# A change to a kernel

A Trainium2 kernel in Tile for eight cores. Each change is traced through the code before it is run; then its result is given, and at the end why.

## The inputs

From the reference program:

~~~python
D_MODEL = 1024
BATCH = 1
SEQ = 1024
DEPTH = 1
HEAD_DIM = 64
ATTN_HEADS = 8
ATTN_KV_HEADS = 2
ATTN_GROUP = ATTN_HEADS // ATTN_KV_HEADS
WINDOW = 128
ATTN_WIDTH = ATTN_HEADS * HEAD_DIM
ATTN_KV_WIDTH = ATTN_KV_HEADS * HEAD_DIM
RET_HEADS = 4
RET_HEAD_DIM = 128
RET_WIDTH = RET_HEADS * RET_HEAD_DIM
RET_CHUNK = 128
PEER_HEADS = 8
PEER_N_KEYS = 128
PEER_N_EXPERTS = PEER_N_KEYS * PEER_N_KEYS
PEER_QUERY_DIM = 256
PEER_HALF_DIM = PEER_QUERY_DIM // 2
PEER_TOPK = 16
PEER_BLOCK = 128
DEEPNORM_ALPHA = (2 * DEPTH) ** 0.25
DEEPNORM_BETA = (8 * DEPTH) ** -0.25
LN_EPS = 1e-5
GN_EPS = 1e-5
IN_SPLITS = (ATTN_WIDTH, ATTN_KV_WIDTH, ATTN_KV_WIDTH, RET_WIDTH, RET_WIDTH, RET_WIDTH, RET_WIDTH, D_MODEL, D_MODEL)
IN_WIDTH = sum(IN_SPLITS)
V_COLUMN_GROUPS = (2, 5)
kernel_name = "hybrid_swa_retention_peer_deepnorm"
_drawn_inputs = setup_float32
def setup_float32(seed: int = 0) -> dict:
    key = jax.random.key(0)
    ks = jax.random.split(key, 16)
    f32 = jnp.float32
    def normal(k, shape, scale):
        return jax.random.normal(k, shape, f32) * scale
    col_scale = np.concatenate([np.full((w,), DEEPNORM_BETA if i in V_COLUMN_GROUPS else 1.0, np.float32)
                                for i, w in enumerate(IN_SPLITS)])
    return {
        "x": normal(ks[0], (BATCH, SEQ, D_MODEL), 1.0),
        "w_in": normal(ks[1], (DEPTH, D_MODEL, IN_WIDTH), D_MODEL ** -0.5) * jnp.asarray(col_scale),
        "attn_sinks": normal(ks[2], (DEPTH, ATTN_HEADS), 0.5),
        "ret_gn_gain": 1.0 + normal(ks[3], (DEPTH, RET_WIDTH), 0.02),
        "w_attn_branch": normal(ks[4], (DEPTH, ATTN_WIDTH, D_MODEL), DEEPNORM_BETA * ATTN_WIDTH ** -0.5),
        "w_ret_branch": normal(ks[5], (DEPTH, RET_WIDTH, D_MODEL), DEEPNORM_BETA * RET_WIDTH ** -0.5),
        "w_out": normal(ks[6], (DEPTH, D_MODEL, D_MODEL), DEEPNORM_BETA * D_MODEL ** -0.5),
        "ln_mix_gain": 1.0 + normal(ks[7], (DEPTH, D_MODEL), 0.02),
        "ln_mix_bias": normal(ks[8], (DEPTH, D_MODEL), 0.02),
        "w_peer_query": normal(ks[9], (DEPTH, D_MODEL, PEER_HEADS * PEER_QUERY_DIM), D_MODEL ** -0.5),
        "peer_sub_keys": normal(ks[10], (DEPTH, 2, PEER_N_KEYS, PEER_HALF_DIM), PEER_HALF_DIM ** -0.5),
        "peer_down": normal(ks[11], (DEPTH, PEER_N_EXPERTS, D_MODEL), D_MODEL ** -0.5),
        "peer_up": normal(ks[12], (DEPTH, PEER_N_EXPERTS, D_MODEL), DEEPNORM_BETA),
        "ln_ffn_gain": 1.0 + normal(ks[13], (DEPTH, D_MODEL), 0.02),
        "ln_ffn_bias": normal(ks[14], (DEPTH, D_MODEL), 0.02),
    }
def setup_float32(seed=0):
    import zlib
    import numpy as np
    out = dict(_drawn_inputs(seed))
    spreads = {}
    factors = {'attn_sinks': 4.683, 'ret_gn_gain': 5.16, 'ln_ffn_gain': 2.741, 'ln_ffn_bias': 2.873}
    for name, (base, spread) in spreads.items():
        noise = np.random.default_rng([zlib.crc32(name.encode()), seed]).standard_normal(out[name].shape)
        drawn = base * np.exp(spread * noise) if base else spread * noise
        out[name] = __import__('jax').numpy.asarray(drawn.astype(out[name].dtype))
    for name, factor in factors.items():
        out[name] = (out[name] * factor).astype(out[name].dtype)
    return out
def setup_inputs():
    return {k: jnp.asarray(v).astype(jnp.bfloat16) for k, v in setup_float32(0).items()}
~~~

## The kernel

This version passes the check below.

~~~python
import contextlib
import ml_dtypes
import numpy as np
import concourse.bass as bass
import concourse.tile as tile
from concourse import mybir
AF = mybir.ActivationFunctionType
ALU = mybir.AluOpType
AX = mybir.AxisListType
BF = mybir.dt.bfloat16
FH = mybir.dt.float16
F32 = mybir.dt.float32
U32 = mybir.dt.uint32
GRP = [list(range(8))]
ALPHA = 2.0 ** 0.25
EPS = 1e-5
def input_shard_spec():
    return {}
def _tables():
    h = np.arange(4, dtype=np.float64)
    lg = np.log1p(-(2.0 ** (-5.0 - h)))
    pos = np.arange(128, dtype=np.float64)
    diff = pos[None, :] - pos[:, None]
    dec = np.where(diff >= 0, np.exp(np.maximum(diff, 0)[None] * lg[:, None, None]), 0.0)
    decT = dec.transpose(1, 0, 2)
    kd = np.exp((127.0 - pos)[:, None] * lg[None, :])
    kd = np.repeat(kd[:, :, None], 128, axis=2)
    qd = np.exp((pos + 1.0)[None, :] * lg[:, None])
    qd = np.broadcast_to(qd[None], (128, 4, 128))
    tab = np.stack([decT, kd, qd], axis=1).astype(np.float16)
    w = np.zeros((8, 128, 28), np.float32)
    for c in range(8):
        for m in range(c):
            w[c, :, m * 4:m * 4 + 4] = np.exp(128.0 * (c - 1 - m) * lg)[None, :]
    dist = (np.arange(128)[:, None] + 128) - np.arange(256)[None, :]
    ok = (dist >= 0) & (dist < 128)
    nd = np.zeros((8, 128, 256), np.float32)
    for c in range(8):
        v = ok & ((np.arange(256)[None, :] >= 128) | (c > 0))
        nd[c] = np.where(v, -dist, -1e30)
    blk = (np.arange(128)[:, None] // 8 == np.arange(128)[None, :] // 8).astype(np.float32) / 1024.0
    sel = np.zeros((128, 24), np.float16)
    p = np.arange(128)
    sel[p, p // 16] = 1.0
    sel[p, 8 + p % 16] = 1.0
    return tab, w, nd.astype(ml_dtypes.bfloat16), blk, sel
def kernel(tc, ins, outs):
    nc = tc.nc
    out = outs[0]
    tab_np, w_np, nd_np, blk_np, sel_np = _tables()
    t_tab = nc.inline_tensor(tab_np, name="t_tab")
    t_w = nc.inline_tensor(w_np.astype(np.float16), name="t_w")
    t_nd = nc.inline_tensor(nd_np, name="t_nd")
    t_blk = nc.inline_tensor(blk_np, name="t_blk")
    t_sel = nc.inline_tensor(sel_np, name="t_sel")
    t_id = nc.inline_tensor(np.eye(128).astype(ml_dtypes.bfloat16), name="t_id")
    t_idh = nc.inline_tensor(np.eye(128).astype(np.float16), name="t_idh")
    io_np = np.broadcast_to(np.arange(128)[:, None], (128, 16)).astype(np.float16).reshape(1, 2048)
    t_io = nc.inline_tensor(io_np.copy(), name="t_io")
    NH = 3
    NS = 2
    NC = 8 - NH
    ND = 8 - NS
    x_d = ins["x"]
    win = ins["w_in"][0].rearrange("(k p) n -> p k n", p=128)
    pid = nc.sync.partition_id()
    prev = (pid + 7) % 8
    V, S, G, T, D = nc.vector, nc.scalar, nc.gpsimd, nc.tensor, nc.sync
    with tc.sbuf_pool(name="c", bufs=1) as gp, \
         tc.tile_pool(name="dr", bufs=1, space=bass.MemoryType.DRAM) as dp, \
         tc.psum_pool(name="pq", bufs=1) as pq, \
         tc.manual_schedule(), contextlib.ExitStack() as es:
        es1 = contextlib.ExitStack()
        cp = es1.enter_context(tc.sbuf_pool(name="p1", bufs=1))
        def ps(dt=F32, shape=(128, 512)):
            return pq.tile(list(shape), dt, name="ps", tag="ps", bufs=7)
        ident = gp.tile([128, 128], BF, name="ident")
        S.dma_start(out=ident[:], in_=t_id[:, :])
        xall = cp.tile([128, 8, 1024], BF, name="xall", tag="w16")
        D.dma_start(out=xall[:, 0, :], in_=x_d[0, 0:128, :])
        winA = cp.tile([128, 8, 352], BF, name="winA", tag="winA")
        D.dma_start(out=winA[:], in_=win[:, :, bass.ds(pid * 352, 352)])
        for b in range(1, 8):
            D.dma_start(out=xall[:, b, :], in_=x_d[0, b * 128:(b + 1) * 128, :])
        xp = cp.tile([128, 1024], BF, name="xp", tag="xp")
        D.dma_start(out=xp[:], in_=x_d[0, bass.ds(prev * 128, 128), :])
        wkv = cp.tile([128, 8, 256], BF, name="wkv", tag="wkv")
        D.dma_start(out=wkv[:], in_=win[:, :, 512:768])
        winB = cp.tile([128, 8, 256], BF, name="winB", tag="wB")
        D.dma_start(out=winB[:], in_=win[:, :, bass.ds(pid * 256 + 2816, 256)])
        identh = gp.tile([128, 128], FH, name="identh")
        D.dma_start(out=identh[:], in_=t_idh[:, :])
        tab3 = cp.tile([128, 3, 512], FH, name="tab3")
        D.dma_start(out=tab3[:], in_=t_tab[:, :, :, :].rearrange("p a h t -> p a (h t)"))
        nd = cp.tile([128, 256], BF, name="nd")
        D.dma_start(out=nd[:], in_=t_nd[bass.ds(pid, 1), :, :].rearrange("a p f -> (a p) f"))
        wts = cp.tile([128, 7, 4], FH, name="wts")
        D.dma_start(out=wts[:].rearrange("p m h -> p (m h)"), in_=t_w[bass.ds(pid, 1), :, :].rearrange("a p f -> (a p) f"))
        sink = cp.tile([128, 8], BF, name="sink")
        D.dma_start(out=sink[:], in_=ins["attn_sinks"][0:1, :].to_broadcast([128, 8]))
        gng = cp.tile([128, 512], BF, name="gng")
        D.dma_start(out=gng[:], in_=ins["ret_gn_gain"][0:1, :].to_broadcast([128, 512]))
        xc = cp.tile([128, 1024], BF, name="xc")
        D.dma_start(out=xc[:], in_=x_d[0, bass.ds(pid * 128, 128), :])
        lgr = cp.tile([16, 128], BF, name="lgr")
        D.dma_start(out=lgr[0:8, :], in_=ins["ln_mix_gain"][0].rearrange("(k p) -> k p", p=128))
        D.dma_start(out=lgr[8:16, :], in_=ins["ln_mix_bias"][0].rearrange("(k p) -> k p", p=128))
        sub = cp.tile([128, 2, 128], BF, name="sub")
        D.dma_start(out=sub[:], in_=ins["peer_sub_keys"][0].rearrange("a n d -> n a d"))
        wab = cp.tile([128, 4, 1024], BF, name="wab")
        D.dma_start(out=wab[:], in_=ins["w_attn_branch"][0].rearrange("(k p) n -> p k n", p=128))
        mhalf = gp.tile([128, 8], F32, name="mhalf")
        V.memset(mhalf[:], -0.5)
        hsA = cp.tile([128, 8, 352], FH, name="hsA", tag="hsA")
        hsB = cp.tile([128, 8, 256], FH, name="hsB")
        hA = cp.tile([128, 8, 352], FH, name="hA")
        hB = cp.tile([128, 8, 256], FH, name="hB")
        ckv = cp.tile([128, 512], BF, name="ckv")
        ckva = cp.tile([128, 8, 512], BF, name="ckva")
        x1T = gp.tile([128, 8, 128], FH, name="x1T")
        x1A = gp.tile([128, 8, 8, 128], FH, name="x1A")
        with tc.collective(replica_groups=GRP, shared_outs=[hA[:], hB[:], ckva[:], x1A[:]], sems=4) as cc:
            xT = cp.tile([128, 8, 1024], BF, name="xT", tag="xT16")
            def tx(b):
                pt = ps(BF, (128, 8, 128))
                for k in range(8):
                    T.transpose(pt[:, k, :], xall[:, b, k * 128:(k + 1) * 128], ident[:])
                V.tensor_copy(xT[:, :, b * 128:(b + 1) * 128], pt[:])
            def mm_b(b, eng):
                p = ps()
                for k in range(8):
                    T.matmul(p[:, :256], xT[:, k, b * 128:(b + 1) * 128], winB[:, k, :], start=(k == 0), stop=(k == 7))
                eng(hsB[:, b, :], p[:, :256])
            tx(0)
            for b in range(8):
                if b < 7:
                    tx(b + 1)
                p = ps()
                for k in range(8):
                    T.matmul(p[:, :352], xT[:, k, b * 128:(b + 1) * 128], winA[:, k, :], start=(k == 0), stop=(k == 7))
                S.copy(hsA[:, b, :], p[:, :352])
            cc.remote_dma_broadcast_einops(hA[:], hsA[:], remote_sem=cc.sems[0], rearrange="R p S x -> S p R x")
            cc.wait_inc(cc.sems[0], 16, acquire=[hA[:]])
            fa = hA[:].rearrange("p r c -> p (r c)")
            fb = hB[:].rearrange("p r c -> p (r c)")
            wrb = cp.tile([128, 4, 1024], BF, name="wrb")
            S.copy(wrb[0:1, 0, 0:1], hsA[0:1, 7, 0:1])
            for h in range(2):
                D.dma_start(out=wrb[:, h * 2:h * 2 + 2, :],
                            in_=ins["w_ret_branch"][0].rearrange("(k p) n -> p k n", p=128)[:, h * 2:h * 2 + 2, :])
            idS = cp.tile([128, 8, 128], BF, name="idS")
            for h in range(8):
                V.tensor_scalar(idS[:, h, :], ident[:], 2.0 ** (-(h + 1)), None, op0=ALU.mult)
            nsk = cp.tile([128, 8], F32, name="nsk")
            V.tensor_scalar(nsk[:], sink[:], -1.0, None, op0=ALU.mult)
            xpT = cp.tile([128, 8, 128], BF, name="xpT")
            pt = ps(BF, (128, 8, 128))
            for k in range(8):
                T.transpose(pt[:, k, :], xp[:, k * 128:(k + 1) * 128], ident[:])
            V.tensor_copy(xpT[:], pt[:])
            mm_b(0, V.tensor_copy)
            kaT = cp.tile([128, 256], FH, name="kaT")
            vp = cp.tile([128, 128], FH, name="vp")
            p = ps()
            for k in range(8):
                T.matmul(p[:, 0:128], wkv[:, k, 0:128], xpT[:, k, :], start=(k == 0), stop=(k == 7))
            for k in range(8):
                T.matmul(p[:, 128:256], xpT[:, k, :], wkv[:, k, 128:256], start=(k == 0), stop=(k == 7))
            S.copy(kaT[:, 0:128], p[:, 0:128])
            S.copy(vp[:], p[:, 128:256])
            pt = ps(BF, (128, 8, 128))
            T.transpose(pt[:, 0, 0:16], lgr[:], ident[0:16, 0:16])
            for a in range(2):
                T.transpose(pt[:, 1 + a, :], sub[:, a, :], ident[:])
            lgc = cp.tile([128, 16], F32, name="lgc")
            skT = gp.tile([128, 2, 128], BF, name="skT")
            S.copy(lgc[:], pt[:, 0, 0:16])
            S.copy(skT[:], pt[:, 1:3, :])
            mm_b(1, V.tensor_copy)
            qv = cp.tile([128, 4, 2, 64], FH, name="qv")
            V.tensor_copy(qv[:], fa[:, 0:512].rearrange("p (g m d) -> p m g d", g=2, m=4))
            kdec = cp.tile([128, 512], FH, name="kdec")
            V.tensor_tensor(kdec[:], fa[:, 1280:1792], tab3[:, 1, :], op=ALU.mult)
            vr = fa[:, 1792:2304]
            pt = ps(FH, (128, 8, 128))
            for m in range(4):
                T.transpose(pt[:, m, :], qv[:, m].rearrange("p g d -> p (g d)"), identh[:])
            T.transpose(pt[:, 4, :], fa[:, 512:640], identh[:])
            qaT = cp.tile([128, 4, 128], FH, name="qaT")
            S.mul(qaT[:], pt[:, 0:4, :], 0.125)
            V.tensor_copy(kaT[:, 128:256], pt[:, 4, :])
            pc = ps()
            for h in range(4):
                T.matmul(pc[:, h * 128:(h + 1) * 128], kdec[:, h * 128:(h + 1) * 128], vr[:, h * 128:(h + 1) * 128], start=True, stop=True)
            V.tensor_copy(ckv[:].rearrange("p (e h) -> p h e", h=4), pc[:].rearrange("p (h e) -> p h e", h=4))
            cc.remote_dma_broadcast_einops(ckva[:], ckv[:], remote_sem=cc.sems[2], repeat="R p f -> S p R f")
            cc.wait_inc(cc.sems[2], 16, acquire=[ckva[:]])
            wo = cp.tile([128, 8, 1024], BF, name="wo", tag="w16")
            wov = ins["w_out"][0].rearrange("(k p) n -> p k n", p=128)
            V.tensor_copy(wo[0:1, 0, 0:1], ckv[0:1, 0:1])
            for h in range(4):
                D.dma_start(out=wo[:, h * 2:h * 2 + 2, :], in_=wov[:, h * 2:h * 2 + 2, :])
            wq = [gp.tile([128, 2, 2048], BF, name="wq%d" % q, tag="w8%d" % q) for q in range(4)]
            for k in range(2):
                D.dma_start(out=wq[k // 2][:, k % 2, :], in_=ins["w_peer_query"][0, k * 128:(k + 1) * 128, :])
            ptr = ps(FH, (128, 8, 128))
            for h in range(4):
                T.transpose(ptr[:, h, :], fa[:, 768 + h * 128:768 + (h + 1) * 128], identh[:])
            for h in range(4):
                T.transpose(ptr[:, 4 + h, :], fa[:, 1280 + h * 128:1280 + (h + 1) * 128], identh[:])
            qrT = cp.tile([128, 4, 128], FH, name="qrT")
            V.tensor_scalar(qrT[:], ptr[:, 0:4, :], 128.0 ** -0.5, None, op0=ALU.mult)
            krT = cp.tile([128, 4, 128], FH, name="krT")
            S.copy(krT[:], ptr[:, 4:8, :])
            mm_b(2, V.tensor_copy)
            mx = cp.tile([128, 8], F32, name="mx")
            nmx = cp.tile([128, 8], F32, name="nmx")
            pr = cp.tile([128, 8, 256], FH, name="pr", tag="pr")
            sums = cp.tile([128, 8], F32, name="sums")
            psc = []
            for hp in range(4):
                g = hp // 2
                p = ps()
                for j in range(2):
                    hd = hp * 2 + j
                    T.matmul(p[:, j * 256:(j + 1) * 256], idS[:, hd, :], nd[:], start=True, stop=False)
                    T.matmul(p[:, j * 256:(j + 1) * 256], qaT[g * 64:(g + 1) * 64, hd % 4, :],
                             kaT[g * 64:(g + 1) * 64, :], start=False, stop=True)
                psc.append(p)
            for hp in range(4):
                h2 = slice(hp * 2, hp * 2 + 2)
                V.tensor_reduce(mx[:, h2], psc[hp][:].rearrange("p (a s) -> p a s", a=2), axis=AX.X, op=ALU.max)
                V.scalar_tensor_tensor(nmx[:, h2], mx[:, h2], -1.0, nsk[:, h2], op0=ALU.mult, op1=ALU.min)
                for j in range(2):
                    hd = hp * 2 + j
                    S.activation(pr[:, hd, :], psc[hp][:, j * 256:(j + 1) * 256], AF.Exp, bias=nmx[:, hd:hd + 1],
                                 accum_out=sums[:, hd:hd + 1])
            tg = cp.tile([128, 512], FH, name="tg")
            S.activation(tg[:], fa[:, 2304:2816], AF.Tanh, scale=0.5)
            qrD = cp.tile([128, 4, 128], FH, name="qrD")
            V.tensor_tensor(qrD[:].rearrange("p h t -> p (h t)"), qrT[:].rearrange("p h t -> p (h t)"), tab3[:, 2, :], op=ALU.mult)
            pS = ps()
            for h in range(4):
                T.matmul(pS[:, h * 128:(h + 1) * 128], krT[:, h, :], qrT[:, h, :], start=True, stop=True)
            rP = cp.tile([128, 4, 128], FH, name="rP")
            V.tensor_tensor(rP[:].rearrange("p h t -> p (h t)"), pS[:], tab3[:, 0, :], op=ALU.mult)
            ckv4 = ckva[:].rearrange("p m (e h) -> p m e h", h=4)
            V.tensor_tensor(ckv4[:, 0:7], ckv4[:, 0:7], wts[:].unsqueeze(2).to_broadcast([128, 7, 128, 4]), op=ALU.mult)
            mm_b(3, V.tensor_copy)
            mm_b(4, S.copy)
            prT = cp.tile([128, 16, 128], FH, name="prT", tag="winA")
            pav = ps()
            for q4 in range(2):
                p = ps(FH, (128, 8, 128))
                for j in range(8):
                    hd, s = (q4 * 8 + j) // 2, j % 2
                    T.transpose(p[:, j, :], pr[:, hd, s * 128:(s + 1) * 128], identh[:])
                V.tensor_copy(prT[:, q4 * 8:(q4 + 1) * 8, :], p[:])
                mm_b(5 + q4, S.copy)
            mm_b(7, S.copy)
            cc.remote_dma_broadcast_einops(hB[:], hsB[:], remote_sem=cc.sems[1], rearrange="R p S x -> S p R x")
            cc.wait_inc(cc.sems[1], 16, acquire=[hB[:]])
            S.copy(wq[1][0:1, 0, 0:1], hsB[0:1, 7, 0:1])
            for k in range(2, 8):
                D.dma_start(out=wq[k // 2][:, k % 2, :], in_=ins["w_peer_query"][0, k * 128:(k + 1) * 128, :])
            lng = cp.tile([128, 1024], BF, name="lng")
            D.dma_start(out=lng[:], in_=ins["ln_mix_gain"][0:1, :].to_broadcast([128, 1024]))
            lnb = cp.tile([128, 1024], BF, name="lnb")
            D.dma_start(out=lnb[:], in_=ins["ln_mix_bias"][0:1, :].to_broadcast([128, 1024]))
            dsrc = ins["peer_down"][0].rearrange("(i j) d -> j i d", j=128)
            dst0 = cp.tile([128, 4, 1024], BF, name="dst0", tag="xT16")
            for q in range(2):
                D.dma_start(out=dst0[:, q * 2:q * 2 + 2, :], in_=dsrc[:, bass.ds(pid * 16 + q * 2, 2), :])
            for hd in range(8):
                kv = hd // 4
                for s in range(2):
                    va = vp[:, kv * 64:(kv + 1) * 64] if s == 0 else fa[:, 640 + kv * 64:640 + (kv + 1) * 64]
                    T.matmul(pav[:, hd * 64:(hd + 1) * 64], prT[:, hd * 2 + s, :], va, start=(s == 0), stop=(s == 1))
            esk = cp.tile([128, 8], F32, name="esk")
            V.tensor_tensor(esk[:], nmx[:], nsk[:], op=ALU.subtract)
            S.activation(esk[:], esk[:], AF.Exp)
            V.tensor_tensor(sums[:], sums[:], esk[:], op=ALU.add)
            rsum = cp.tile([128, 8], F32, name="rsum")
            V.reciprocal(rsum[:], sums[:])
            attn = cp.tile([128, 8, 64], FH, name="attn")
            V.tensor_tensor(attn[:], pav[:].rearrange("p (h d) -> p h d", h=8),
                            rsum[:].unsqueeze(2).to_broadcast([128, 8, 64]), op=ALU.mult)
            gsil = cp.tile([128, 512], F32, name="gsil")
            V.scalar_tensor_tensor(gsil[:], tg[:], 1.0, fa[:, 2304:2816], op0=ALU.add, op1=ALU.mult)
            V.scalar_tensor_tensor(gsil[:], gsil[:], 0.5, gng[:], op0=ALU.mult, op1=ALU.mult)
            pro = ps()
            for h in range(4):
                hs = slice(h * 128, (h + 1) * 128)
                T.matmul(pro[:, hs], rP[:, h, :], vr[:, hs], start=True, stop=False)
                for m in range(7):
                    T.matmul(pro[:, hs], qrD[:, h, :], ckv4[:, m, :, h], start=False, stop=(m == 6))
            aT = cp.tile([128, 8, 128], FH, name="aT")
            af = attn[:].rearrange("p h d -> p (h d)")
            pt = ps(FH, (128, 8, 128))
            for c in range(4):
                T.transpose(pt[:, c, :], af[:, c * 128:(c + 1) * 128], identh[:])
            S.mul(aT[:, 0:4, :], pt[:, 0:4, :], 0.5)
            st = cp.tile([128, 4, 6], F32, name="st")
            mv = cp.tile([128, 4, 2], F32, name="mv")
            for h in range(4):
                V.bn_stats(st[:, h, :], pro[:, h * 128:(h + 1) * 128])
            for h in range(4):
                V.bn_aggr(mv[:, h, :], st[:, h, :])
            rstd = cp.tile([128, 4], F32, name="rstd")
            V.tensor_scalar(rstd[:], mv[:, :, 1], EPS, None, op0=ALU.add)
            G.tensor_tensor(rstd[:], rstd[:], mhalf[:, 0:4], op=ALU.pow)
            th = cp.tile([128, 2, 1024], FH, name="th", tag="pr")
            tab = cp.tile([128, 2, 1024], FH, name="tab", tag="hsA")
            ta, tb = tab[:, 0, :], tab[:, 1, :]
            for hf in range(2):
                S.activation(tab[:, :, hf * 512:(hf + 1) * 512],
                             fb.rearrange("p (a f) -> p a f", a=2)[:, :, hf * 512:(hf + 1) * 512], AF.Tanh, scale=0.5)
            rn = cp.tile([128, 512], F32, name="rn")
            ret = cp.tile([128, 512], FH, name="ret")
            for h in range(4):
                hs = slice(h * 128, (h + 1) * 128)
                V.scalar_tensor_tensor(rn[:, hs], pro[:, hs], mv[:, h, 0:1], gsil[:, hs], op0=ALU.subtract, op1=ALU.mult)
            for h in range(4):
                hs = slice(h * 128, (h + 1) * 128)
                V.tensor_scalar(ret[:, hs], rn[:, hs], rstd[:, h:h + 1], None, op0=ALU.mult)
            pa = [ps(), ps()]
            for hf in range(2):
                for c in range(4):
                    T.matmul(pa[hf][:], aT[:, c, :], wab[:, c, hf * 512:(hf + 1) * 512], start=(c == 0), stop=(c == 3))
            pt = ps(FH, (128, 8, 128))
            for c in range(4):
                T.transpose(pt[:, c, :], ret[:, c * 128:(c + 1) * 128], identh[:])
            S.mul(aT[:, 4:8, :], pt[:, 0:4, :], 0.5)
            mg = cp.tile([128, 1024], FH, name="mg")
            mgT = cp.tile([128, 8, 128], FH, name="mgT")
            for hf in range(2):
                fs = slice(hf * 512, (hf + 1) * 512)
                V.scalar_tensor_tensor(th[:, 0, fs], ta[:, fs], 1.0, pa[hf][:], op0=ALU.add, op1=ALU.mult)
            pb = [ps(), ps()]
            for hf in range(2):
                for c in range(4):
                    T.matmul(pb[hf][:], aT[:, 4 + c, :], wrb[:, c, hf * 512:(hf + 1) * 512], start=(c == 0), stop=(c == 3))
            for hf in range(2):
                fs = slice(hf * 512, (hf + 1) * 512)
                V.scalar_tensor_tensor(th[:, 1, fs], tb[:, fs], 1.0, pb[hf][:], op0=ALU.add, op1=ALU.mult)
                V.tensor_tensor(mg[:, fs], th[:, 0, fs], th[:, 1, fs], op=ALU.add)
                p = ps(FH, (128, 8, 128))
                for c in range(4):
                    T.transpose(p[:, c, :], mg[:, (hf * 4 + c) * 128:(hf * 4 + c + 1) * 128], identh[:])
                S.copy(mgT[:, hf * 4:hf * 4 + 4, :], p[:, 0:4, :])
            pz = [ps(), ps()]
            for hf in range(2):
                for c in range(8):
                    T.matmul(pz[hf][:], mgT[:, c, :], wo[:, c, hf * 512:(hf + 1) * 512], start=(c == 0), stop=(c == 7))
            z1 = cp.tile([128, 1024], F32, name="z1", tag="wB")
            s6 = cp.tile([128, 2, 6], F32, name="s6")
            for hf in range(2):
                fs = slice(hf * 512, (hf + 1) * 512)
                V.scalar_tensor_tensor(z1[:, fs], xc[:, fs], ALPHA, pz[hf][:], op0=ALU.mult, op1=ALU.add)
                V.bn_stats(s6[:, hf, :], z1[:, fs])
            m2 = cp.tile([128, 2], F32, name="m2")
            V.bn_aggr(m2[:], s6[:])
            r1 = cp.tile([128, 1], F32, name="r1")
            V.tensor_scalar(r1[:], m2[:, 1:2], EPS, None, op0=ALU.add)
            G.tensor_tensor(r1[:], r1[:], mhalf[:, 0:1], op=ALU.pow)
            nb = cp.tile([128, 1], F32, name="nb")
            V.scalar_tensor_tensor(nb[:], m2[:, 0:1], -1.0, r1[:], op0=ALU.mult, op1=ALU.mult)
            x1n = cp.tile([128, 1024], FH, name="x1n")
            S.activation(x1n[:, 512:1024], z1[:, 512:1024], AF.Identity, scale=r1[:], bias=nb[:])
            V.tensor_scalar(x1n[:, 0:512], z1[:, 0:512], m2[:, 0:1], r1[:], op0=ALU.subtract, op1=ALU.mult)
            for o in range(2):
                p = ps(FH, (128, 8, 128))
                for c in range(4):
                    T.transpose(p[:, c, :], x1n[:, (o * 4 + c) * 128:(o * 4 + c + 1) * 128], identh[:])
                for c in range(4):
                    k = o * 4 + c
                    if c < 2 + (o == 0):
                        V.tensor_scalar(x1T[:, k, :], p[:, c, :], lgc[:, k:k + 1], lgc[:, 8 + k:9 + k], op0=ALU.mult, op1=ALU.add)
                    else:
                        S.activation(x1T[:, k, :], p[:, c, :], AF.Identity, scale=lgc[:, k:k + 1], bias=lgc[:, 8 + k:9 + k])
            cc.remote_dma_broadcast_einops(x1A[:], x1T[:], remote_sem=cc.sems[3], repeat="R p k t -> S p R k t")
            cc.wait_inc(cc.sems[3], 16, acquire=[x1A[:]])
        x1h = gp.tile([128, 1024], FH, name="x1h")
        G.tensor_tensor(x1h[:], x1n[:], lng[:], op=ALU.mult)
        G.tensor_tensor(x1h[:], x1h[:], lnb[:], op=ALU.add)
        io = gp.tile([128, 128, 16], FH, name="io")
        blk = gp.tile([128, 128], F32, name="blk")
        gb2 = gp.tile([128, 2, 128], BF, name="gb2")
        sel = gp.tile([128, 24], FH, name="sel")
        x1p = gp.tile([128, 8, 128], FH, name="x1p")
        pk3 = gp.tile([128, 3, 8, 16], FH, name="pk3")
        pT = gp.tile([128, 3, 128], FH, name="pT")
        x1d = dp.tile([128, 1024], FH, name="x1d")
        ed = dp.tile([128, 8, 16], U32, name="ed")
        gd = dp.tile([128, 8, 16], F32, name="gd")
        qT = cp.tile([128, 16, 128], FH, name="qT", tag="wkv")
        hs_ = gp.tile([128, 16, 128], F32, name="hs_", tag="hs")
        def query(h):
            p = ps()
            for j in range(2):
                for k in range(8):
                    T.matmul(p[:, j * 128:(j + 1) * 128], wq[k // 2][:, k % 2, (h * 2 + j) * 128:(h * 2 + j + 1) * 128], x1T[:, k, :],
                             start=(k == 0), stop=(k == 7))
            S.copy(qT[:, h * 2:h * 2 + 2, :], p[:, 0:256].rearrange("p (a t) -> p a t", a=2))
        def score(h):
            p = ps()
            for j in range(2):
                T.matmul(p[:, j * 128:(j + 1) * 128], qT[:, h * 2 + j, :], skT[:, j, :], start=True, stop=True)
            S.copy(hs_[:, h * 2:h * 2 + 2, :], p[:, 0:256].rearrange("p (a t) -> p a t", a=2))
        query(0)
        for h in range(1, 8):
            query(h)
            score(h - 1)
        score(7)
        dwT = [gp.tile([128, 4, 8, 128], BF, name="dwT%d" % q, tag="w8%d" % q) for q in range(4)]
        def trans(i, src):
            p = ps(BF, (128, 8, 128))
            for k in range(8):
                T.transpose(p[:, k, :], src[:, k * 128:(k + 1) * 128], ident[:])
            S.copy(dwT[i // 4][:, i % 4, :, :], p[:])
        for i in range(4):
            trans(i, dst0[:, i, :])
        es1.close()
        p2 = es.enter_context(tc.sbuf_pool(name="p2", bufs=1, reuse_waits="tile"))
        act = p2.tile([128, 16, NC, 128], FH, name="act")
        uw = p2.tile([128, 16, 1024], BF, name="uw")
        grv = [p2.tile([128, 8, 256], FH, name="grv%d" % c) for c in range(ND)]
        yrv = [p2.tile([128, 8, 128], BF, name="yrv%d" % c, tag="yrv", bufs=ND) for c in range(ND)]
        orw = [p2.tile([128, 8, 128], BF, name="orv%d" % c) for c in range(ND, 8)]
        orv = [t[:, :, 0:128].bitcast(BF) for t in grv] + [t[:] for t in orw]
        es3 = contextlib.ExitStack()
        p3 = es3.enter_context(tc.sbuf_pool(name="p3", bufs=1, reuse_waits="tile"))
        dst = []
        def load_down(q):
            t = p3.tile([128, 2, 1024], BF, name="dst%d" % q, tag="dst", bufs=3)
            D.dma_start(out=t[:], in_=dsrc[:, bass.ds(pid * 16 + 4 + q * 2, 2), :])
            dst.append(t)
        for q in range(3):
            load_down(q)
        def down(i):
            for hf in range(2):
                p = ps()
                for k in range(8):
                    T.matmul(p[:, 0:64 * NC], dwT[i // 4][:, i % 4, k, :], x1A[:, hf * 4:(hf + 1) * 4, k, 0:16 * NC],
                             start=(k == 0), stop=(k == 7))
                S.activation(act[:, i].rearrange("p c (r t) -> p r c t", r=8)[:, hf * 4:hf * 4 + 4],
                             p[:, 0:64 * NC].rearrange("p (r c t) -> p r c t", r=4, c=NC), AF.Gelu)
        hv = p3.tile([128, 16, 16], F32, name="hv")
        hi = p3.tile([128, 16, 16], U32, name="hi")
        def top16(rows, vals, idxs):
            for r, v in zip(rows, vals):
                V.max(v[:, 0:8], r)
            for r, v, x in zip(rows, vals, idxs):
                V.max_index(x[:, 0:8], v[:, 0:8], r)
            for r, v in zip(rows, vals):
                V.match_replace(r, v[:, 0:8], r, -3e38)
            for r, v in zip(rows, vals):
                V.max(v[:, 8:16], r)
            for r, v, x in zip(rows, vals, idxs):
                V.max_index(x[:, 8:16], v[:, 8:16], r)
        for sg in range(0, 16, 2):
            top16([hs_[:, sg + u, :] for u in range(2)], [hv[:, sg + u, :] for u in range(2)], [hi[:, sg + u, :] for u in range(2)])
        cand = p3.tile([128, 8, 112], F32, name="cand")
        hv4 = hv[:].rearrange("p (h a) s -> p h a s", a=2)
        V.tensor_tensor(cand[:, :, 0:64].rearrange("p h (a b) -> p h a b", a=4),
                        hv4[:, :, 0, 0:4].unsqueeze(3).to_broadcast([128, 8, 4, 16]),
                        hv4[:, :, 1, :].unsqueeze(2).to_broadcast([128, 8, 4, 16]), op=ALU.add)
        V.tensor_tensor(cand[:, :, 64:112].rearrange("p h (a b) -> p h a b", a=12),
                        hv4[:, :, 0, 4:16].unsqueeze(3).to_broadcast([128, 8, 12, 4]),
                        hv4[:, :, 1, 0:4].unsqueeze(2).to_broadcast([128, 8, 12, 4]), op=ALU.add)
        D.dma_start(out=x1d[:], in_=x1h[:])
        D.dma_start(out=x1p[:], in_=x1d[:].flatten().rearrange("(c p f) -> p c f", c=8, p=128))
        D.dma_start(out=io[:].rearrange("p a b -> p (a b)"), in_=t_io[0:1, :].to_broadcast([128, 2048]))
        D.dma_start(out=sel[:], in_=t_sel[:, :])
        D.dma_start(out=blk[:], in_=t_blk[:, :])
        for a, nm in ((0, "ln_ffn_gain"), (1, "ln_ffn_bias")):
            D.dma_start(out=gb2[:, a, :], in_=ins[nm][0].rearrange("(q f) -> q f", q=8).unsqueeze(0).to_broadcast([16, 8, 128]))
        def step(i):
            if i < 6:
                trans(4 + 2 * i, dst[i][:, 0, :])
                trans(5 + 2 * i, dst[i][:, 1, :])
                if i + 3 < 6:
                    load_down(i + 3)
            down(i)
        for i in range(3):
            step(i)
        usrc = ins["peer_up"][0].rearrange("(i j) d -> j i d", j=128)[:, bass.ds(pid * 16, 16), :]
        for b4 in range(4):
            D.dma_start(out=uw[:, b4 * 4:(b4 + 1) * 4, :], in_=usrc[:, b4 * 4:(b4 + 1) * 4, :])
        step(3)
        hie = gp.tile([128, 16, 16, 16], FH, name="hie", tag="hs")
        for a in range(2):
            S.copy(hie[:, a * 8:a * 8 + 8], hi[:].rearrange("p (h a) s -> p a h s", a=2)[:, a].unsqueeze(3).to_broadcast([128, 8, 16, 16]))
        tv = p3.tile([128, 8, 16], F32, name="tv")
        ti = p3.tile([128, 8, 16], U32, name="ti")
        for h in range(0, 8, 2):
            top16([cand[:, h + u, :] for u in range(2)], [tv[:, h + u, :] for u in range(2)], [ti[:, h + u, :] for u in range(2)])
        gt = p3.tile([128, 8, 16], F32, name="gt")
        V.tensor_tensor(gt[:], tv[:], tv[:, :, 0:1].to_broadcast([128, 8, 16]), op=ALU.subtract)
        step(4)
        S.activation(gt[:], gt[:], AF.Exp)
        step(5)
        step(6)
        ab = p3.tile([128, 4, 128], U32, name="ab")
        tif = ti[:].rearrange("p h k -> p (h k)")
        V.tensor_scalar(ab[:, 0, :], tif, 4, None, op0=ALU.logical_shift_right)
        V.tensor_scalar(ab[:, 1, :], tif, 15, None, op0=ALU.bitwise_and)
        V.tensor_scalar(ab[:, 2, :], tif, 2, None, op0=ALU.logical_shift_right)
        V.tensor_scalar(ab[:, 3, :], tif, 3, None, op0=ALU.bitwise_and)
        abf = p3.tile([128, 4, 128], F32, name="abf")
        V.tensor_copy(abf[:], ab[:])
        lo = p3.tile([128, 128], F32, name="lo")
        V.tensor_scalar(lo[:], abf[:, 0, :], 3.5, None, op0=ALU.is_gt)
        V.scalar_tensor_tensor(abf[:, 2, :], abf[:, 2, :], -12.0, abf[:, 0, :], op0=ALU.add, op1=ALU.subtract)
        V.tensor_tensor(abf[:, 3, :], abf[:, 3, :], abf[:, 1, :], op=ALU.subtract)
        V.tensor_tensor(abf[:, 2:4, :], abf[:, 2:4, :], lo[:].unsqueeze(1).to_broadcast([128, 2, 128]), op=ALU.mult)
        abh = p3.tile([128, 2, 8, 16], FH, name="abh")
        V.tensor_tensor(abh[:].rearrange("p a h k -> p a (h k)"), abf[:, 0:2, :], abf[:, 2:4, :], op=ALU.add)
        oh = p3.tile([128, 16, 16, 16], FH, name="oh")
        V.tensor_tensor(oh[:], abh[:].rearrange("p a h k -> p (a h) k").unsqueeze(2).to_broadcast([128, 16, 16, 16]),
                        io[:, 0:16, :].unsqueeze(1).to_broadcast([128, 16, 16, 16]), op=ALU.is_equal)
        V.tensor_tensor(oh[:], oh[:], hie[:], op=ALU.mult)
        for w in (8, 4, 2):
            V.tensor_tensor(oh[:, :, 0:w, :], oh[:, :, 0:w, :], oh[:, :, w:2 * w, :], op=ALU.add)
        V.tensor_tensor(pk3[:, 0:2].rearrange("p a h k -> p (a h) k"), oh[:, :, 0, :], oh[:, :, 1, :], op=ALU.add)
        ef = p3.tile([128, 8, 16], F32, name="ef")
        V.scalar_tensor_tensor(ef[:], pk3[:, 0], 128.0, pk3[:, 1], op0=ALU.mult, op1=ALU.add)
        eu = p3.tile([128, 8, 16], U32, name="eu")
        V.tensor_copy(eu[:], ef[:])
        D.dma_start(out=ed[:], in_=eu[:])
        gs = p3.tile([128, 8], F32, name="gs")
        V.tensor_reduce(gs[:], gt[:], axis=AX.X, op=ALU.add)
        V.reciprocal(gs[:], gs[:])
        V.tensor_tensor(gt[:], gt[:], gs[:].unsqueeze(2).to_broadcast([128, 8, 16]), op=ALU.mult)
        D.dma_start(out=gd[:], in_=gt[:])
        V.tensor_copy(pk3[:, 2], gt[:])
        step(7)
        pt = ps(FH, (128, 8, 128))
        for a in range(3):
            T.transpose(pt[:, a, :], pk3[:, a].rearrange("p h k -> p (h k)"), identh[:])
        V.tensor_copy(pT[:], pt[:, 0:3, :])
        es3.close()
        p4 = es.enter_context(tc.sbuf_pool(name="p4", bufs=1, reuse_waits="tile"))
        with tc.collective(replica_groups=GRP, shared_outs=[t[:] for t in grv + yrv + orw], sems=24) as cc:
            xr, ei, gc, acc = {}, {}, {}, {}
            for c in range(NC, 8):
                cs = slice(c * 16, (c + 1) * 16)
                ei[c] = p4.tile([128, 16], U32, name="ei%d" % c)
                D.dma_start(out=ei[c][:], in_=ed[cs].rearrange("t h k -> h t k"))
                gc[c] = p4.tile([128, 16], F32, name="gc%d" % c)
                D.dma_start(out=gc[c][:], in_=gd[cs].rearrange("t h k -> h t k"))
                xr[c] = p4.tile([128, 1024], FH, name="xr%d" % c, tag="xr", bufs=2)
                D.dma_start(out=xr[c][:], in_=x1d[cs, :].unsqueeze(0).to_broadcast([8, 16, 1024]))
                acc[c] = p4.tile([128, 16], F32, name="acc%d" % c)
                V.memset(acc[c][:], 0.0)
            gbuf = {}
            ring = []
            def gather(c, k, up_row):
                t = ring.pop(0)
                G.indirect_dma_start(out=t, out_offset=None, in_=ins["peer_up" if up_row else "peer_down"][0],
                                     in_offset=bass.IndirectOffsetOnAxis(ap=ei[c][:, k:k + 1], axis=0))
                if up_row:
                    rows.append((c, k, t, slot[0]))
                else:
                    gbuf[c, k] = t
            rows = []
            wd, spb, last = {}, {}, {}
            zrow = p4.tile([1, 128], FH, name="zrow")
            V.memset(zrow[:], 0.0)
            def spread(c):
                V.tensor_tensor(gl[c][:], gl[c][:], gc[c][:], op=ALU.mult)
                wd[c] = p4.tile([128, 16, 16], FH, name="wd%d" % c)
                V.tensor_tensor(wd[c][:], gl[c][:].unsqueeze(2).to_broadcast([128, 16, 16]),
                                sel[:, 8:24].unsqueeze(1).to_broadcast([128, 16, 16]), op=ALU.mult)
            def sparse_up(c, k, t):
                if k == 0:
                    spb[c] = pq.tile([128, 512], F32, name="sp", tag="sp", bufs=1)
                    T.matmul(spb[c][:, 0:128], identh[0:1, :], zrow[:], start=True, stop=False)
                for j in range(8):
                    T.matmul(spb[c][:, j * 16:(j + 1) * 16], t[:, j * 128:(j + 1) * 128], wd[c][:, k, :],
                             start=False, stop=(k == 15 and j == 7))
                ring.append(t)
                if k == 15:
                    ysb[c] = p4.tile([128, 128], FH, name="ysb", tag="ysb", bufs=1)
                    S.copy(ysb[c][:].rearrange("p (t j) -> p j t", j=8), spb.pop(c)[:, 0:128].rearrange("p (j t) -> p j t", j=8))
                    fs[c] = max(slot[0] + 1, ND * 2)
            ysb, fs = {}, {c: 2 * c + 3 for c in range(ND)}
            def sparse(lag):
                while rows and rows[0][3] <= slot[0] - lag and rows[0][0] in wd and done[rows[0][0]] + 2 <= slot[0]:
                    c, k, t, _ = rows.pop(0)
                    sparse_up(c, k, t)
            def more(tag):
                t = gp.tile([128, 4, 1024], BF, name="gring_" + tag, tag=tag)
                ring.extend(t[:, q, :] for q in range(4))
            def dot(c, k):
                t = gbuf.pop((c, k))
                ring.append(t)
                pd = p4.tile([128, 1024], FH, name="pd", tag="pd", bufs=3)
                if k % 3 == 2 if c == NC else k % 8 == 7:
                    V.scalar_tensor_tensor(pd[:], t, 1.0, xr[c][:], op0=ALU.mult, op1=ALU.mult, accum_out=acc[c][:, k:k + 1])
                else:
                    V.tensor_tensor(pd[:], t, xr[c][:], op=ALU.mult)
                    S.activation(pd[:], pd[:], AF.Copy, accum_out=acc[c][:, k:k + 1])
            gl, Ls, pw = {}, {}, {}
            def weigh_gelu(c):
                gl[c] = p4.tile([128, 16], F32, name="gl", tag="gl", bufs=2)
                S.activation(gl[c][:], acc[c][:], AF.Gelu)
            def weigh_mask(c):
                V.tensor_tensor(gl[c][:], gl[c][:], gc[c][:], op=ALU.mult)
                Ls[c] = p4.tile([128, 8, 16], FH, name="L", tag="L", bufs=2)
                V.tensor_tensor(Ls[c][:], gl[c][:].unsqueeze(1).to_broadcast([128, 8, 16]),
                                sel[:, 0:8].unsqueeze(2).to_broadcast([128, 8, 16]), op=ALU.mult)
            def weigh_mm(c):
                pw[c] = ps()
                T.matmul(pw[c][:, 0:16], Ls.pop(c)[:].rearrange("p h k -> p (h k)"), sel[:, 8:24], start=True, stop=True)
            def weigh_put(c):
                V.tensor_copy(pT[:, 2, c * 16:(c + 1) * 16], pw.pop(c)[:, 0:16])
            AB = {}
            def onehot(c):
                A = p4.tile([128, 128, 16], FH, name="A", tag="A", bufs=2)
                B = p4.tile([128, 128, 16], FH, name="B", tag="B", bufs=2)
                ts_ = slice(c * 16, (c + 1) * 16)
                bc = lambda a: pT[:, a, ts_].unsqueeze(1).to_broadcast([128, 128, 16])
                V.tensor_tensor(A[:], io[:], bc(0), op=ALU.is_equal)
                V.tensor_tensor(A[:], A[:], bc(2), op=ALU.mult)
                V.tensor_tensor(B[:], io[:], bc(1), op=ALU.is_equal)
                AB[c] = (A, B)
            def gates(c):
                A, B = AB.pop(c)
                gs_ = p4.tile([128, 8, 16, 16], FH, name="gs_", tag="gs_", bufs=2)
                gv = gs_[:].rearrange("p r i t -> p (r i) t")
                for t4 in range(4):
                    p = ps()
                    for j in range(4):
                        t = t4 * 4 + j
                        T.matmul(p[:, j * 128:(j + 1) * 128], B[:, :, t], A[:, :, t], start=True, stop=True)
                    S.copy(gv[:, :, t4 * 4:(t4 + 1) * 4], p[:].rearrange("p (t i) -> p i t", t=4))
                cc.remote_dma_broadcast_einops(grv[c][:], gs_[:].rearrange("p r i t -> p r (i t)"),
                                               remote_sem=cc.sems[c], rearrange="R p S x -> S p R x")
                cc.wait_inc(cc.sems[c], 16, acquire=[grv[c][:]])
            def mult(c, i0=0, i1=16):
                a = act[:, i0:i1, c % NC, :].rearrange("p i (r t) -> p i r t", r=8)
                g = grv[c][:].rearrange("p r (i t) -> p i r t", i=16)[:, i0:i1]
                if c < NC:
                    V.tensor_tensor(a, a, g, op=ALU.mult)
                else:
                    S.copy(a, g)
            ups = {}
            def up(c, dh):
                if dh == 0:
                    ups[c] = p4.tile([128, 1024], BF, name="part", tag="part", bufs=2)
                p, part = ps(), ups[c]
                ds_ = slice(dh * 512, (dh + 1) * 512)
                for i in range(16):
                    T.matmul(p[:], act[:, i, c % NC, :], uw[:, i, ds_], start=(i == 0), stop=(i == 15))
                (S.copy if dh == 0 else V.tensor_copy)(part[:, ds_], p[:])
                if dh:
                    cc.remote_dma_broadcast_einops(yrv[c][:], part[:], remote_sem=cc.sems[8 + c],
                                                   rearrange="R (S t) (c f) -> S (t c) R f", sizes=dict(c=8))
                    cc.wait_inc(cc.sems[8 + c], 16, acquire=[yrv[c][:]])
            fin = {}
            def fin_sum(c):
                if c >= ND:
                    p = ps(FH, (128, 8, 128))
                    fin[c] = {"p": p[:, 0, :]}
                    T.transpose(p[:, 0, :], ysb[c][:], identh[:])
                    return
                p = ps()
                fin[c] = {"p": p[:, 0:128]}
                for r in range(8):
                    T.matmul(p[:, 0:128], ident[:], yrv[c][:, r, :], start=(r == 0), stop=(r == 7))
            def fin_z(c):
                f = fin[c]
                f["z"] = p4.tile([128, 128], F32, name="z", tag="z", bufs=2)
                sq = p4.tile([128, 128], F32, name="sq", tag="sq", bufs=1)
                f["ss"] = p4.tile([128, 2], F32, name="ss", tag="ss", bufs=2)
                V.scalar_tensor_tensor(f["z"][:], x1p[:, c, :], ALPHA, f["p"], op0=ALU.mult, op1=ALU.add,
                                       accum_out=f["ss"][:, 0:1])
                V.scalar_tensor_tensor(sq[:], f["z"][:], 1.0, f["z"][:], op0=ALU.mult, op1=ALU.mult, accum_out=f["ss"][:, 1:2])
            def fin_mean(c):
                fin[c]["pm"] = ps()
                T.matmul(fin[c]["pm"][:, 0:2], blk[:], fin[c]["ss"][:], start=True, stop=True)
            def fin_var(c):
                f = fin[c]
                f["mm"] = p4.tile([128, 2], F32, name="mm", tag="mm", bufs=2)
                V.tensor_copy(f["mm"][:], f["pm"][:, 0:2])
                f["vr"] = p4.tile([128, 1], F32, name="vr_", tag="vr_", bufs=2)
                V.scalar_tensor_tensor(f["vr"][:], f["mm"][:, 0:1], f["mm"][:, 0:1], f["mm"][:, 1:2], op0=ALU.mult, op1=ALU.subtract)
                V.tensor_scalar(f["vr"][:], f["vr"][:], -1.0, EPS, op0=ALU.mult, op1=ALU.add)
                G.tensor_tensor(f["vr"][:], f["vr"][:], mhalf[:, 0:1], op=ALU.pow)
            def fin_out(c):
                f = fin.pop(c)
                z = f["z"]
                V.tensor_scalar(z[:], z[:], f["mm"][:, 0:1], f["vr"][:], op0=ALU.subtract, op1=ALU.mult)
                V.tensor_tensor(z[:], z[:], gb2[:, 0, :], op=ALU.mult)
                ob = p4.tile([128, 128], BF, name="ob", tag="ob", bufs=2)
                V.tensor_tensor(ob[:], z[:], gb2[:, 1, :], op=ALU.add)
                cc.remote_dma_broadcast_einops(orv[c], ob[:], remote_sem=cc.sems[16 + c], repeat="R p f -> S p R f")
                cc.wait_inc(cc.sems[16 + c], 16, acquire=[orv[c]])
                D.dma_start(out=out[0].flatten().rearrange("(r c p f) -> c p r f", r=8, c=8, p=128)[c], in_=orv[c])
            todo = [(c, k) for c in range(NC, 8) for k in range(16)]
            gq = [(c, k, False) for c, k in todo] + [(c, k, True) for c in range(ND, 8) for k in range(16)]
            done = {}
            slot = [-1]
            def feed(n):
                for _ in range(n):
                    if gq and ring:
                        gather(*gq.pop(0))
            def dots(n):
                for _ in range(n):
                    if todo and todo[0] in gbuf:
                        c, k = todo.pop(0)
                        dot(c, k)
                        if k == 15:
                            done[c] = slot[0]
            more("hs")
            more("w80")
            more("w81")
            feed(7)
            onehot(0)
            onehot(1)
            step(8)
            step(9)
            gates(0)
            step(10)
            dots(2)
            feed(2)
            gates(1)
            dots(1)
            feed(2)
            step(11)
            more("w82")
            onehot(2)
            step(12)
            dots(3)
            feed(3)
            gates(2)
            onehot(3)
            mult(0, 0, 13)
            step(13)
            dots(2)
            feed(4)
            step(14)
            gates(3)
            step(15)
            more("w83")
            dots(1)
            mult(0, 13, 16)
            dots(4)
            feed(4)
            for s_ in range(24):
                slot[0] = s_
                c, dh = s_ // 2, s_ % 2
                if dh and c + 1 < ND:
                    mult(c + 1)
                for q in sorted(fs):
                    if s_ == fs[q] + 1:
                        fin_z(q)
                    elif s_ == fs[q] + 2:
                        fin_var(q)
                    elif s_ == fs[q] + 3:
                        fin_out(q)
                dots(2)
                if s_ == 0:
                    onehot(4)
                for k in list(done):
                    if k >= ND:
                        if s_ == done[k] + 1:
                            spread(k)
                        continue
                    if s_ == done[k] + 1:
                        weigh_mask(k)
                    if s_ == done[k] + 3:
                        weigh_put(k)
                        onehot(k)
                dots(2)
                if c < ND:
                    up(c, dh)
                feed(4)
                sparse(2 if c < ND else 0)
                if s_ == 2:
                    gates(4)
                for k in list(done):
                    if s_ == done[k]:
                        weigh_gelu(k)
                    elif k < ND and s_ == done[k] + 2:
                        weigh_mm(k)
                    elif k < ND and s_ == done[k] + 4:
                        gates(k)
                for q in sorted(fs):
                    if s_ == fs[q]:
                        fin_sum(q)
                    elif s_ == fs[q] + 1:
                        fin_mean(q)
            assert not (gq or rows or fin or todo) and len(fs) == 8
~~~

## The check

Each version is built for the chip and then run in the instruction-level simulator with its race detector on. The run must end, and the outputs must be finite and agree with the reference within bounds. A version can fail by a data race, a semaphore race, a deadlock, NaN or inf, wrong values, a read of memory that it has not written, or a refusal by the build. The simulator fills memory that was never written with NaN and refuses most reads of bytes that still belong to an earlier tile. Tile gives a tile its slot at its first write; tiles of one tag take their slots in the order in which the code first writes them, while other ready work may be reordered; a deadlock over slots is found when the kernel is built.

## Change 1, to the kernel above

~~~diff
--- before.py
+++ after.py
@@ -118,7 +118,7 @@
         ckv = cp.tile([128, 512], BF, name="ckv")
         ckva = cp.tile([128, 8, 512], BF, name="ckva")
         x1T = gp.tile([128, 8, 128], FH, name="x1T")
-        x1A = gp.tile([128, 8, 8, 128], FH, name="x1A")
+        x1A = gp.tile([128, 8, 8, 128], FH, name="x1A", tag="x16")
         with tc.collective(replica_groups=GRP, shared_outs=[hA[:], hB[:], ckva[:], x1A[:]], sems=4) as cc:
             xT = cp.tile([128, 8, 1024], BF, name="xT", tag="xT16")
             def tx(b):
@@ -589,9 +589,9 @@
                 while rows and rows[0][3] <= slot[0] - lag and rows[0][0] in wd and done[rows[0][0]] + 2 <= slot[0]:
                     c, k, t, _ = rows.pop(0)
                     sparse_up(c, k, t)
-            def more(tag):
-                t = gp.tile([128, 4, 1024], BF, name="gring_" + tag, tag=tag)
-                ring.extend(t[:, q, :] for q in range(4))
+            def more(tag, n=4):
+                t = gp.tile([128, n, 1024], BF, name="gring_" + tag, tag=tag)
+                ring.extend(t[:, q, :] for q in range(n))
             def dot(c, k):
                 t = gbuf.pop((c, k))
                 ring.append(t)
@@ -671,9 +671,9 @@
                     T.matmul(p[:, 0:128], ident[:], yrv[c][:, r, :], start=(r == 0), stop=(r == 7))
             def fin_z(c):
                 f = fin[c]
-                f["z"] = p4.tile([128, 128], F32, name="z", tag="z", bufs=2)
+                f["z"] = p4.tile([128, 128], F32, name="z", tag="z", bufs=3)
                 sq = p4.tile([128, 128], F32, name="sq", tag="sq", bufs=1)
-                f["ss"] = p4.tile([128, 2], F32, name="ss", tag="ss", bufs=2)
+                f["ss"] = p4.tile([128, 2], F32, name="ss", tag="ss", bufs=3)
                 V.scalar_tensor_tensor(f["z"][:], x1p[:, c, :], ALPHA, f["p"], op0=ALU.mult, op1=ALU.add,
                                        accum_out=f["ss"][:, 0:1])
                 V.scalar_tensor_tensor(sq[:], f["z"][:], 1.0, f["z"][:], op0=ALU.mult, op1=ALU.mult, accum_out=f["ss"][:, 1:2])
@@ -682,19 +682,18 @@
                 T.matmul(fin[c]["pm"][:, 0:2], blk[:], fin[c]["ss"][:], start=True, stop=True)
             def fin_var(c):
                 f = fin[c]
-                f["mm"] = p4.tile([128, 2], F32, name="mm", tag="mm", bufs=2)
+                f["mm"] = p4.tile([128, 2], F32, name="mm", tag="mm", bufs=3)
                 V.tensor_copy(f["mm"][:], f["pm"][:, 0:2])
-                f["vr"] = p4.tile([128, 1], F32, name="vr_", tag="vr_", bufs=2)
+                f["vr"] = p4.tile([128, 1], F32, name="vr_", tag="vr_", bufs=3)
                 V.scalar_tensor_tensor(f["vr"][:], f["mm"][:, 0:1], f["mm"][:, 0:1], f["mm"][:, 1:2], op0=ALU.mult, op1=ALU.subtract)
                 V.tensor_scalar(f["vr"][:], f["vr"][:], -1.0, EPS, op0=ALU.mult, op1=ALU.add)
                 G.tensor_tensor(f["vr"][:], f["vr"][:], mhalf[:, 0:1], op=ALU.pow)
             def fin_out(c):
                 f = fin.pop(c)
                 z = f["z"]
-                V.tensor_scalar(z[:], z[:], f["mm"][:, 0:1], f["vr"][:], op0=ALU.subtract, op1=ALU.mult)
-                V.tensor_tensor(z[:], z[:], gb2[:, 0, :], op=ALU.mult)
+                V.scalar_tensor_tensor(z[:], z[:], f["mm"][:, 0:1], gb2[:, 0, :], op0=ALU.subtract, op1=ALU.mult)
                 ob = p4.tile([128, 128], BF, name="ob", tag="ob", bufs=2)
-                V.tensor_tensor(ob[:], z[:], gb2[:, 1, :], op=ALU.add)
+                V.scalar_tensor_tensor(ob[:], z[:], f["vr"][:], gb2[:, 1, :], op0=ALU.mult, op1=ALU.add)
                 cc.remote_dma_broadcast_einops(orv[c], ob[:], remote_sem=cc.sems[16 + c], repeat="R p f -> S p R f")
                 cc.wait_inc(cc.sems[16 + c], 16, acquire=[orv[c]])
                 D.dma_start(out=out[0].flatten().rearrange("(r c p f) -> c p r f", r=8, c=8, p=128)[c], in_=orv[c])
@@ -744,10 +743,11 @@
             gates(3)
             step(15)
             more("w83")
+            more("x16", 8)
             dots(1)
             mult(0, 13, 16)
             dots(4)
-            feed(4)
+            feed(6)
             for s_ in range(24):
                 slot[0] = s_
                 c, dh = s_ // 2, s_ % 2
@@ -776,7 +776,7 @@
                 dots(2)
                 if c < ND:
                     up(c, dh)
-                feed(4)
+                feed(6)
                 sparse(2 if c < ND else 0)
                 if s_ == 2:
                     gates(4)
~~~

### Trace

1. The hunks, in order.
 - `x1A` gains `tag="x16"` in pool `gp`; its shape is unchanged.
 - `more(tag, n=4)` makes a ring tile of `n` rows.
 - `z` and `ss` go from 2 to 3 bufs.
 - `mm` and `vr_` go from 2 to 3 bufs. `fin_out` folds three Vector operations into two.
 - `more("x16", 8)` follows `more("w83")`; the next feed becomes `feed(6)`.
 - The feed in the slot loop goes from 4 to 6, which moves gathers, `sparse_up`, `fs`, `ysb` and `fin` in time.

2. Size and space. `x1A` holds 8*8*128*2 = 16384 bytes per partition, and `gring_x16` holds 8*1024*2 = 16384. The tag keeps its size in `gp`. Pool `p4` grows by 512 bytes for `z` and by 16 or so for the small tiles, so a space sum is not needed.

3. Does a gather overwrite `x1A` while it is still read? The local readers are the `down(i)` matmuls. The last is `down(15)` in `step(15)`, printed just before `more("x16", 8)`, and no later line names `x1A`. Remote writers finish before `cc.wait_inc(cc.sems[3], 16, acquire=[x1A[:]])`, inside the first collective. The first gather into the new tile therefore waits for the release after `down(15)`. That puts the GpSimd queue behind PE, and PE's `down(15)` needs only `dwT[3]`, `x1A` and PSUM drained by ScalarE. None of these comes from a later GpSimd instruction.

4. Ring count before the loop. 12 rows after `hs`, `w80` and `w81`.
 - `feed(7)` leaves 5; 2 dots give 7; `feed(2)` 5; 1 dot 6; `feed(2)` 4.
 - `w82` gives 8; 3 dots 11; `feed(3)` 8; 2 dots 10; `feed(4)` 6.
 - `w83` gives 10; `x16` 18; 5 dots 23; `feed(6)` 17.
 So 24 rows are gathered, 13 are dotted, and 11 + 17 = 28 rows agrees with 20 + 8. The six popped are older rows, so no x16 row is written yet.

5. Slots. Each dots up to 4 and feeds up to 6.
 - Slot 0: 17 dotted, `done[5]=0`, 30 gathered, 15 free.
 - Slot 3: 29 dotted, 48 gathered, 9 free. All down rows are in.
 - Slot 4: 33 dotted, `done[6]=4`, 6 up rows held, 7 free.
 - Slot 5: `spread(6)`; 12 up rows, 5 free.
 - Slot 6: 18 up rows, 3 free; `sparse(2)` takes the 6 rows of slot 4.
 - Slot 7: 24 up rows; 12 consumed.
 - Slot 8: 48 dotted, `done[7]=8`; 30 up rows; c=6 reaches k=15, so `fs[6] = max(9, 12) = 12`.
 - Slot 9: `spread(7)`; the last 2 up rows are fed.
 - Slot 10: c=7, k 0 to 13 (14 rows).
 - Slot 11: k 14 and 15, so `fs[7] = 12`.
 The ring never starves a dot, since every down row precedes the up rows in `gq`.

6. Does `ysb`, with `bufs=1`, lock up? `ysb[6]` is written in slot 8 and read by `T.transpose(p[:, 0, :], ysb[c][:], identh[:])` in slot 12. The copy into `ysb[7]` is in slot 11, ahead of that read in the code. With feed 4 the finish slots were 12 and 14, so `fs[6]=13` and the read came first. The inverted order is new. ScalarE must hold the second copy until PE has done the slot 12 transpose.

7. Is that a cycle? Between the copy and the transpose PE has `fin_sum(4)` (slot 11, `fs[4]=11`) and `fin_mean(4)` (slot 12). `fin_sum(4)` needs `yrv[4]`, sent from `up(4, 1)` in slot 9. `fin_mean(4)` needs `ss`, from Vector's `fin_z(4)`. The `ps` tiles nearby are drained by Vector, or by ScalarE copies that precede the blocked one (`up(5, 0)` in slot 10). The transpose itself needs `ysb[6]`, copied in slot 8. So nothing before it needs a ScalarE instruction after the blocked copy, and it can run and free the slot.

8. Can the builder accept a slot whose release is printed later? The same kernel has it already: `xr` has `bufs=2`, and the setup loop prints the DMA into `xr[7]` before any `dot` reads `xr[5]`. That version builds, with the DMA waiting for 16 later dots. The `ysb` wait has this form and, by step 7, no ring of waits.

9. Tile lifetimes at coinciding slots. `z(4)` lives over slots 12 to 14. Slot 13 adds `z(6)` and `z(7)`, three tiles. In slot 14 the sorted loop runs `fin_out(4)` before `fin_z(5)`, so three again.
 - `mm` and `vr_`: slot 13 has (4). Slot 14 runs `fin_out(4)`, then adds (6) and (7). Slot 15 adds (5) before `fin_out(6)` and `fin_out(7)`, three tiles.
 - `ss` is last read by `fin_mean` in its own slot, so two suffice.
 With 2 bufs Vector would have waited for its own later instruction; 3 closes that.

10. PSUM. `sp` has one bank: `spb[6]` is copied in slot 8 and `spb[7]` starts in slot 10. `ps` and `sp` are 7 + 1 = 8 banks as before. In slots 12 and 13 live `ps` tiles are `fin_sum` (4), (6), (7), (5) and three `fin_mean` tiles at most, and (4) drains in Vector order first.

11. New `fin_out` arithmetic. `(z - mean) * gain`, then `* vr + bias`, equals the old `((z - mean) * vr) * gain + bias`. The scalars `mm[:, 0:1]` and `vr` are F32 [128,1], `gb2` is a BF tensor input, all in SBUF starting at partition 0, and exactly two tensor inputs are used. `vr` is written by GpSimd's pow one slot earlier, and Tile orders it. `ob` with 2 bufs takes 6 and 7 in slot 15, and 5 in slot 16 waits for an earlier send.

12. Other coupled tiles. `gl[7]` in slot 8 needs `gl[5]`, last read by `weigh_mask(5)` in slot 1. `spread(6)` in slot 5 follows `weigh_gelu(6)` in slot 4. `gates(5)` in slot 4 precedes `mult(5)` in slot 9. At the end `gq`, `rows` and `todo` are empty, the last `fin_out` is slot 16, and `fs` has 8 entries, so the assert holds.

13. More indirect gathers are in flight. The Trainium skill's hang page warns of too many descriptors for the Pool queue's carveout, but gives no figure for this shape; nothing printed settles it.

14. Weighing. The riskiest new access is the ScalarE copy into `ysb[7]` before `ysb[6]` is read. It is closed by the transpose depending on nothing behind that copy, with `xr` as the form already accepted. The reuse of `x1A` is closed by `step(15)` preceding `more("x16", 8)`. The forecast is a pass, with a residual risk of a slot deadlock.

Verdict before the run: it passes the check (chance of passing: 80 in 100).

### Result

The version passed the check.

## Why change 1 passed

A near version deadlocked:

~~~text
concourse.bass_interp.DeadlockException: Deadlock detected!
Tile z_2952 (needed by I-2955, InstTensorScalarPtr from kernel.py::677) is waiting for a slot of tag 'z' (without tag= or offset=, a tile's tag is its name) of pool 'p4' (bufs=2); all of that tag's slots are held by z_2930, z_2947.
If the tiles on a line above must be live at the same time, raise bufs= for their tag or give some of them another tag.
Core 0, ins I-2956, InstTensorScalarPtr from kernel.py::679 deadlocked waiting for instruction I-2955, InstTensorScalarPtr from kernel.py::677 to complete in instruction I-2956
[cut]
~~~

From that version to this one:

~~~diff
--- before.py
+++ after.py
@@ -672,7 +672,7 @@
             def fin_z(c):
                 f = fin[c]
-                f["z"] = p4.tile([128, 128], F32, name="z", tag="z", bufs=2)
+                f["z"] = p4.tile([128, 128], F32, name="z", tag="z", bufs=3)
                 sq = p4.tile([128, 128], F32, name="sq", tag="sq", bufs=1)
-                f["ss"] = p4.tile([128, 2], F32, name="ss", tag="ss", bufs=2)
+                f["ss"] = p4.tile([128, 2], F32, name="ss", tag="ss", bufs=3)
                 V.scalar_tensor_tensor(f["z"][:], x1p[:, c, :], ALPHA, f["p"], op0=ALU.mult, op1=ALU.add,
                                        accum_out=f["ss"][:, 0:1])
@@ -683,7 +683,7 @@
             def fin_var(c):
                 f = fin[c]
-                f["mm"] = p4.tile([128, 2], F32, name="mm", tag="mm", bufs=2)
+                f["mm"] = p4.tile([128, 2], F32, name="mm", tag="mm", bufs=3)
                 V.tensor_copy(f["mm"][:], f["pm"][:, 0:2])
-                f["vr"] = p4.tile([128, 1], F32, name="vr_", tag="vr_", bufs=2)
+                f["vr"] = p4.tile([128, 1], F32, name="vr_", tag="vr_", bufs=3)
                 V.scalar_tensor_tensor(f["vr"][:], f["mm"][:, 0:1], f["mm"][:, 0:1], f["mm"][:, 1:2], op0=ALU.mult, op1=ALU.subtract)
                 V.tensor_scalar(f["vr"][:], f["vr"][:], -1.0, EPS, op0=ALU.mult, op1=ALU.add)
~~~

With more rows fed per slot, `sparse_up` ends chunks 6 and 7 in slots 8 and 11. `fs[c] = max(slot[0] + 1, ND * 2)` then gives 12 for both, beside `fs[4]=11` and `fs[5]=13`. The easiest place to break was therefore the finish tiles. Slot 12 writes z(4). Slot 13 writes z(6) and z(7), while z(4) is still needed by `fin_out(4)` in slot 14. Three tiles must live at once, and `name="z", tag="z", bufs=3` provides that.

The near version kept `bufs=2`. Its message has `z_2952` waiting while `z_2930` and `z_2947` hold the slots; by the code's order these are z(7), z(4) and z(6). The release of z(4) needs a Vector instruction queued behind the blocked one. Under `tc.manual_schedule()` each engine issues its instructions in the order of the code, so neither can move. I-2956, the squaring line, waits on I-2955.

By the same count `mm` and `vr_` need three in slot 15: `fin_var(5)` is queued before `fin_out(6)` and `fin_out(7)`. With two, that would block too (not run). For `ss`, two would do, because `fin_mean` on TensorE releases each tile. The rule comes from the message and the code's order. Such a deadlock yields no program, so no chip run is concerned.

The trace in hindsight. Step 9 decided it: it counted three live `z` tiles in slots 13 and 14 and three `mm` and `vr_` tiles in slot 15, and said that with two Vector would wait for its own later instruction. The near run shows this for `z`; for `mm` and `vr_` it is not run.

Step 3 is false in "Remote writers finish before `cc.wait_inc(cc.sems[3], 16, acquire=[x1A[:]])`". That call only declares a count; the later `down` reads of `x1A` wait for it. The reuse stays ordered, since the gathers into `x16` follow those reads.

Step 2 is loose: `ss`, `mm` and `vr_` add 8 + 8 + 4 = 20 bytes per partition before padding, not 16, and small growth alone does not make a space sum needless. Only the pass shows that the pools fit.

The pass settles the `ysb` doubt of steps 6 to 8, since a slot deadlock is found when the kernel is built. It settles the descriptor doubt of step 13 for the simulator only; step 13 rightly left that open for want of a printed figure.

To carry over. When a change to feed rates moves finish slots, recount how many tiles of each tag are live when finishes coincide. Check whether the instruction releasing the oldest tile is queued behind the one that needs its slot.
